# A change to a kernel

A Trainium2 kernel in Tile. Each change is traced through the code before it is run; then its result is given, and at the end why.

## The inputs

From the reference program:

~~~python
D_MODEL = 1024
BATCH = 1
SEQ = 2048
DEPTH = 1
GRID_W = 64
CTX_LEN = 256
POOL_WIDTH = 512
POOL_WINDOWS = (2, 4, 8, 16)
POOL_GROUPS = len(POOL_WINDOWS)
POOL_GROUP_DIM = POOL_WIDTH // POOL_GROUPS
MLSTM_HEADS = 4
QK_HEAD_DIM = 64
V_HEAD_DIM = 128
QK_WIDTH = MLSTM_HEADS * QK_HEAD_DIM
MLSTM_WIDTH = MLSTM_HEADS * V_HEAD_DIM
N_GATES = 4 * MLSTM_HEADS
MIX_WIDTH = POOL_WIDTH + MLSTM_WIDTH
IN_WIDTH = POOL_WIDTH + 2 * QK_WIDTH + 2 * MLSTM_WIDTH + N_GATES
CONV_W = 3
CHUNK = 64
D_FF = -(-8 * D_MODEL // (3 * 256)) * 256
EPS = 1e-6
kernel_name = 'hybrid_pool_mlstm_dit_block'
_drawn_inputs = setup_inputs
def setup_inputs(seed: int = 0) -> dict:
    key = jax.random.key(seed)
    ks = jax.random.split(key, 20)
    f32 = jnp.float32
    nrm = lambda k, shape, s: jax.random.normal(k, shape, f32) * s
    gate_i = nrm(ks[7], (DEPTH, 2 * MLSTM_HEADS), 0.1)
    gate_f = 3.0 + 3.0 * jax.random.uniform(ks[8], (DEPTH, 2 * MLSTM_HEADS), f32)
    return {
        'x': nrm(ks[0], (BATCH, SEQ, D_MODEL), 1.0),
        'c': nrm(ks[1], (BATCH, D_MODEL), 1.0),
        'ctx': nrm(ks[2], (BATCH, CTX_LEN, D_MODEL), 1.0),
        'c_ctx': nrm(ks[3], (D_MODEL,), 1.0),
        'w_ada': nrm(ks[4], (DEPTH, D_MODEL, 6 * D_MODEL), D_MODEL ** -0.5),
        'b_ada': nrm(ks[5], (DEPTH, 6 * D_MODEL), 0.02),
        'norm1': 1.0 + nrm(ks[6], (DEPTH, D_MODEL), 0.02),
        'w_in': nrm(ks[9], (DEPTH, D_MODEL, IN_WIDTH), D_MODEL ** -0.5),
        'conv_qk': nrm(ks[10], (DEPTH, CONV_W, 2 * QK_WIDTH), CONV_W ** -0.5),
        'gate_bias': jnp.concatenate([gate_i, gate_f], axis=-1),
        'pool_w': nrm(ks[11], (DEPTH, POOL_GROUPS, POOL_GROUP_DIM, POOL_GROUP_DIM), POOL_GROUP_DIM ** -0.5),
        'pool_scale': 1.0 + nrm(ks[12], (DEPTH, POOL_WIDTH), 0.02),
        'head_norm': 1.0 + nrm(ks[13], (DEPTH, MLSTM_WIDTH), 0.02),
        'w_out': nrm(ks[14], (DEPTH, MIX_WIDTH, D_MODEL), MIX_WIDTH ** -0.5),
        'norm2': 1.0 + nrm(ks[15], (DEPTH, D_MODEL), 0.02),
        'w_up': nrm(ks[16], (DEPTH, D_MODEL, 2 * D_FF), D_MODEL ** -0.5),
        'w_down': nrm(ks[17], (DEPTH, D_FF, D_MODEL), D_FF ** -0.5),
        'norm_f': 1.0 + nrm(ks[18], (D_MODEL,), 0.02),
    }
def setup_inputs(seed=0):
    import zlib
    import numpy as np
    out = dict(_drawn_inputs(seed))
    spreads = {}
    factors = {'ctx': 22.919,
     'c_ctx': 11.539,
     'norm1': 5.38,
     'pool_scale': 6.681,
     'head_norm': 64.0,
     'norm2': 14.811,
     'norm_f': 8.294}
    for name, (base, spread) in spreads.items():
        noise = np.random.default_rng([zlib.crc32(name.encode()), seed]).standard_normal(out[name].shape)
        drawn = base * np.exp(spread * noise) if base else spread * noise
        out[name] = __import__('jax').numpy.asarray(drawn.astype(out[name].dtype))
    for name, factor in factors.items():
        out[name] = (out[name] * factor).astype(out[name].dtype)
    return out
~~~

## The kernel

This version passes the check below. Parts that the changes do not touch are left out, as marked.

~~~python
from contextlib import ExitStack
import concourse.bass as bass
import concourse.tile as tile
from concourse import mybir
from concourse.masks import make_identity
from concourse._compat import with_exitstack
F32 = mybir.dt.float32
F32R = mybir.dt.float32r
BF16 = mybir.dt.bfloat16
AF = mybir.ActivationFunctionType
ALU = mybir.AluOpType
PSUM = bass.MemoryType.PSUM
DRAM = bass.MemoryType.DRAM
# ... lines 14 to 16 left out
def tile_hybrid_block(ctx: ExitStack, tc: tile.TileContext, x, c, cx, c_ctx, w_ada, b_ada, norm1, w_in, conv_qk,
                      gate_bias, pool_w, pool_scale, head_norm, w_out, norm2, w_up, w_down, norm_f, out):
    nc = tc.nc
    P = 128
    T, D = x.shape[1], x.shape[2]
    TC = cx.shape[1]
    KD = D // P
    NB = T // 512
    NCH = T // P
    NCC = TC // P
# ... lines 27 to 30 left out
    w_ada, w_in, conv_qk, pool_w, w_out, w_up, w_down = (a[0] for a in (w_ada, w_in, conv_qk, pool_w, w_out, w_up,
                                                                        w_down))
    O_Q, O_K, O_V, O_O, O_G = 512, 768, 1024, 1536, 2048
    def pool(name, bufs=1, side="left"):
        return tc.tile_pool(name=name, bufs=bufs, side=side, reuse_waits="tile")
    def psum(name, bufs):
        return tc.tile_pool(name=name, bufs=bufs, space=PSUM, reuse_waits="tile")
    def r32(ap):
        return ap.bitcast(F32)
    const = ctx.enter_context(tc.tile_pool(name="const", bufs=1))
    dram = ctx.enter_context(tc.tile_pool(name="dram", bufs=1, space=DRAM))
# ... lines 42 to 60 left out
    rwp = keep.enter_context(pool("rw", 3))
    vtp = keep.enter_context(pool("vt", 4))
    p1 = ExitStack()
    pfs = ExitStack()
    gps = pfs.enter_context(psum("gps", 1))
    tp = p1.enter_context(psum("tp", 3))
    mm = p1.enter_context(psum("mm", 4))
    ep = ExitStack()
    early = ep.enter_context(pool("early", 1, "right"))
# ... lines 70 to 79 left out
    def small_vectors():
        rows = early.tile([P, P], F32, name="rows")
        for o, n, src in ((C_BADA, 48, b_ada), (C_N1, 8, norm1), (C_N2, 8, norm2), (C_PS, 4, pool_scale),
                          (C_HN, 4, head_norm)):
            nc.scalar.dma_start(rows[o:o + n], src.rearrange("o (k p) -> (o k) p", p=P))
        nc.scalar.dma_start(rows[C_CV:C_CV + 12], conv_qk.rearrange("j (k p) -> (j k) p", p=P))
        nc.scalar.dma_start(gbias, gate_bias.to_broadcast([P, 16]))
        pv = gps.tile([P, 512], F32, name="gps")
        nc.tensor.transpose(out=pv[:, :NV], in_=rows[:NV, :], identity=ident[:NV, :NV])
        nc.vector.tensor_copy(vecs, pv[:, :NV])
    A1 = const.tile([P, 2, KD], F32, name="A1")
# ... lines 91 to 97 stand in the diff
    s_so = dram.tile([512, T], F32, name="s_so")
    s_pm = dram.tile([512, T], F32, name="s_pm")
    s_R = dram.tile([NCH, 2, 4, P], F32, name="s_R")
    s_W = dram.tile([NCH, 2, 4, P], F32, name="s_W")
    s_x1 = dram.tile([T, D], F32, name="s_x1")
    s_ha = dram.tile([2, P, 7, 4, 512], F32, name="s_ha")
    s_hb = dram.tile([2, P, 7, 4, 512], F32, name="s_hb")
    s_act = dram.tile([7, NF // 2, P, 2, 512], F32, name="s_act")
    s_t = dram.tile([4, NF // 2, P, 512], F32, name="s_t")
    s_g = dram.tile([4, D], F32, name="s_g")
    tokq = const.tile([P, 3, 2, 4, NCH], F32, name="tokq")
    wkc = const.tile([P, 2, 4, NCC], F32, name="wkc")
    decx = const.tile([P, 4, NCH], F32, name="decx")
    decc = const.tile([P, 4, NCC], F32, name="decc")
# ... lines 112 to 118 left out
    def split(src, hi, lo, eng_hi, eng_lo):
        if eng_hi is nc.scalar:
            nc.scalar.copy(hi, src)
        else:
            eng_hi.tensor_copy(hi, src)
        eng_lo.tensor_tensor(lo, src, r32(hi), op=ALU.subtract)
    def gate_chain(sp, psp, GI, GF, PP, nch, is_ctx):
# ... lines 126 to 164 left out
        for d in range(2):
            st = slice(None, None, 1 - 2 * d)
# ... lines 167 to 179 left out
        for d in range(2):
            st = slice(None, None, 1 - 2 * d)
# ... lines 182 to 193 left out
        for d in range(2):
            pp = slice(d * 64, d * 64 + 64)
            st = slice(None, None, 1 - 2 * d)
# ... lines 197 to 202 left out
        wk = sp.tile([PP, P], F32, name="wk")
        nc.scalar.activation(wk, ci, AF.Exp, bias=cols[:, 1:2])
# ... lines 205 to 223 left out
        for q, t in enumerate((ci, wk, gd)):
            nc.tensor.transpose(out=pt[:, q * P:(q + 1) * P], in_=t, identity=ident)
        fl = "p q d h c -> p (q d h c)"
        nc.vector.tensor_copy(tokq[:, 0:2].rearrange(fl), pt[:, 0:2 * P])
        nc.vector.tensor_scalar(tokq[:, 2:3].rearrange(fl), pt[:, 2 * P:3 * P], 8.0, None, op0=ALU.mult)
    ORDER = [0, 1, 4, 3, 5, 2, 6]
    TH = T // 2
    small_done = []
    def load_rows(sm, xp, src, rows):
        xs = []
        ss = sm.tile([P, 2], F32, name="ss")
        for i, r in enumerate(rows):
            xt = xp.tile([P, D], F32, name="xt")
            nc.scalar.dma_start(xt, src[r * P:(r + 1) * P, :])
            jk = sm.tile([P, D], BF16, name="jk", bufs=1)
            nc.scalar.activation(jk, xt, AF.Square, accum_out=ss[:, i:i + 1])
            xs.append(xt)
        rs = rstd_of(sm, ss, D, 2, "n")
        for i in range(2):
            nc.vector.tensor_scalar(xs[i], xs[i], rs[:, i:i + 1], None, op0=ALU.mult)
        return xs
    def turn(psp, name, xs, hb, a, b):
        for k0 in range(0, KD, 2):
            pt = psp.tile([P, 512], F32, name=name)
            for kk in range(2):
                for e in range(2):
                    o = kk * 256 + e * P
                    nc.tensor.transpose(out=pt[:, o:o + P], in_=xs[e][:, (k0 + kk) * P:(k0 + kk + 1) * P],
                                        identity=ident)
            for kk in range(2):
                k = k0 + kk
                src = pt[:, kk * 256:(kk + 1) * 256].rearrange("p (e c) -> p e c", e=2)
                dst = hb[:, 0:6:5, k] if k < 4 else hb[:, 1:3, k - 4]
                if kk:
# ... lines 258 to 263 stand in the diff
            e.tensor_tensor(v[o], v[x_], v[y_], op=ALU.subtract)
        nc.sync.dma_start(dst, hb.rearrange("p b k c -> p (b k) c"))
    gat = const.tile([P, NCH, 16], F32, name="gat")
    pn = ExitStack()
    sm = pn.enter_context(pool("p1s", 2))
    wvp = pn.enter_context(pool("wvp", 1))
    xp = pn.enter_context(pool("xp", 4))
    qp = pn.enter_context(pool("qp", 2))
    with pool("adap", 4, "right") as ap_:
        pa = [mm.tile([P, 512], F32, name="mm") for i in range(4)]
        for k in range(KD):
            for h in range(2):
                wt = ap_.tile([P, D], F32, name="wada", bufs=6)
                w_last = nc.sync.dma_start(wt, w_ada[k * P:(k + 1) * P, h * D:(h + 1) * D])
# ... lines 278 to 289 left out
        mrow = [ap_.tile([P, D], F32, name="wada", bufs=6)[0:4] for _ in range(2)]
        pt = gps.tile([P, 512], F32, name="gps")
        for m in range(4):
            o = mrow[m // 2][:, m % 2 * 512:(m % 2 + 1) * 512]
            if m % 2:
                nc.scalar.copy(o, pa[m][0:4, :])
# ... lines 296 to 301 left out
        nc.scalar.copy(mod.rearrange("p m w -> p (m w)"), pt[:, :64])
        nc.vector.tensor_tensor(mod[:, :, 0:2], mod[:, :, 0:2], mod[:, :, 2:4], op=ALU.add)
        for w in (1, 0):
            nc.vector.tensor_tensor(B1[:, w], mod[:, 0:8, w], vecs[:, C_BADA:C_BADA + 8], op=ALU.add)
            nc.vector.tensor_tensor(A1[:, w], mod[:, 8:16, w], vecs[:, C_BADA + 8:C_BADA + 16], op=ALU.add)
            nc.vector.scalar_tensor_tensor(A1[:, w], A1[:, w], 1.0, vecs[:, C_N1:C_N1 + 8], op0=ALU.add, op1=ALU.mult)
# ... lines 308 to 310 left out
    for k in range(0, KD, 2):
        st = xp.tile([P, D], F32, name="xt")
        sv = st.rearrange("p (k b c) -> p k b c", k=2, b=2)
        with tc.issue_after(w_last.ins):
            nc.sync.dma_start(st.rearrange("p (k c) -> p k c", k=2),
                              w_in[k * P:(k + 2) * P, O_V:O_V + 512].rearrange("(k p) c -> p k c", p=P))
        split(sv, wvh[:, k:k + 2, :, 0:256], wvl[:, k:k + 2, :, 0:256], nc.scalar, nc.vector)
    wgs = sm.tile([P, KD, 2, 8], F32, name="wgs", bufs=1)
    with tc.issue_after(w_last.ins):
        nc.sync.dma_start(wgs.rearrange("p k b g -> p k (b g)"),
                          w_in[:, O_G:O_G + 16].rearrange("(k p) c -> p k c", p=P))
    split(wgs, wvh[:, :, :, 256:264], wvl[:, :, :, 256:264], nc.vector, nc.vector)
    def v_chunk(q, e, gdst, dst):
# ... lines 324 to 326 left out
        for b in range(2):
# ... lines 328 to 334 left out
            if b:
                nc.scalar.copy(vst[:, 2:4, 0:128], pvv)
# ... lines 337 to 340 left out
    def gates_to(g, GI, GF, nch, doff):
        for d in range(2):
            for G, o in ((GI, 0), (GF, 8)):
                nc.vector.tensor_copy(
                    G[:, d * doff:d * doff + 4 * nch].rearrange("p (h c) -> p h c", c=nch),
# ... lines 346 to 352 stand in the diff
            ks = slice(4 * kh, 4 * kh + 4)
            split(hb[:, blk], qh[:, ks, e], ql[:, ks, e], nc.scalar, nc.gpsimd if i == 3 else nc.vector)
        return hb, (qh, ql)
    def conv_silu(y, pre, n, w, dst):
# ... lines 357 to 364 left out
    NP = NCH // 2
    with pool("ctxp", 1, "right") as cp:
        _, qc = prep_pair(xc, 1)
        xs = load_rows(sm, xp, x, pair_rows(0))
        gc_ = cp.tile([P, NCC, 16], F32, name="cgat")
        for i in range(NCC):
            v_chunk(qc, i, gc_[:, i], s_vc[i * P:(i + 1) * P, :])
# ... lines 372 to 375 left out
        gates_to(gc_, GI, GF, NCC, 32)
        gates = gate_chain(cp, gps, GI, GF, 64, NCC, True)
        next(gates)
        cur = prep_pair(xs, 0)
        for i in range(2):
# ... lines 381 to 387 stand in the diff
            pk = mm.tile([P, 512], F32, name="mm")
            pk_ = pk[:, :TC].rearrange("p (e c) -> p e c", e=2)
            for k in range(KD):
                nc.tensor.matmul(pk_, lhsT=hi[:, k], rhs=qc[0][:, k], start=(k == 0), stop=False)
# ... lines 392 to 399 left out
            nc.scalar.dma_start(s_kc[i * P:(i + 1) * P, :], cy)
        for _ in gates:
            pass
    onr = const.tile([P, P], F32R, name="onr")
    nc.vector.tensor_copy(onr, ones)
    def ada_acc(seg, n, sp, bufs=4):
# ... lines 406 to 414 left out
        ah, al = (sp.tile([P, 512], F32R, name="adaw", bufs=bufs) for _ in range(2))
        split(acc, ah, al, nc.scalar, nc.vector)
        def finish(psp, pname, **kw):
            row = sp.tile([P, 512], F32, name="adacc")[0:1]
            nc.sync.dma_start(row, b_ada[:, cs])
            ps = psp.tile([P, 512], F32, name=pname, **kw)
            nc.tensor.matmul(ps, lhsT=onr, rhs=ah, start=True, stop=False)
            nc.tensor.matmul(ps, lhsT=onr, rhs=al, start=False, stop=True)
            nc.vector.tensor_tensor(row, ps[0:1, :], row, op=ALU.add)
# ... lines 424 to 426 left out
    bpa = pB.enter_context(pool("hBa", 1, "right"))
# ... lines 428 to 430 left out
    def load_B(src, j, stp, name, bufs=3):
        t = b_tile(j)
        for k in range(4):
            st = stp.tile([P, 512], F32, name=name, bufs=bufs)
            nc.scalar.dma_start(st, src[:, ORDER[j], k])
            split(st, t[:, 0, k], t[:, 1, k], nc.scalar, nc.gpsimd if k % 2 else nc.vector)
        Btile[j] = t
    for p_ in range(NP):
        hb, q = cur
        ca, cb = pair_rows(p_)
        if p_ + 1 < NP:
            xs = load_rows(sm, xp, x, pair_rows(p_ + 1))
        v_chunk(q, 0, gat[:, ca], s_v[ca * P:(ca + 1) * P, :])
        i = p_ % 4
        sums(hb, s_ha[p_ // 4].rearrange("p b k c -> p (b k) c")[:, :, i * P:(i + 1) * P],
             (nc.vector, nc.gpsimd, nc.vector, nc.gpsimd))
        if p_ + 1 < NP:
            cur = prep_pair(xs, 0)
        v_chunk(q, 1, gat[:, cb], s_v[cb * P:(cb + 1) * P, :])
# ... lines 450 to 452 left out
    bpb = pB.enter_context(pool("hBb", 1, "right"))
    def operands(raws, wp, pool_eng=nc.gpsimd):
        A11, A12, A21, A22 = (raws[i][:, 4 * j:4 * j + 4] for i in range(2) for j in range(2))
        mem = {}
        def wsum(a, b, op, eng=nc.vector):
            t = wp[0].tile([P, 4, P], F32, name="ws", bufs=3)
            eng.tensor_tensor(t, a, b, op=op)
            return t
        def make(i):
            if i == 4:
                mem["s1"] = wsum(A21, A22, ALU.add, pool_eng)
                mem["s2"] = wsum(mem["s1"], A11, ALU.subtract)
            src = (A11 if i == 0 else A12 if i == 1 else A22 if i == 6 else mem["s2"] if i == 4 else
                   mem["s1"] if i == 3 else wsum(A11, A21, ALU.subtract, pool_eng) if i == 5 else
                   wsum(A12, mem["s2"], ALU.subtract))
            if i < 2:
                hi, lo = (vtp.tile([P, 4, P], F32R, name="vt") for _ in range(2))
            else:
                hi = wp[0].tile([P, 4, P], F32R, name="wh", bufs=5)
                lo = wp[0].tile([P, 4, P], F32R, name="wl", bufs=5)
# ... lines 473 to 486 stand in the diff
        pg = psp.tile([P, 512], F32, name="pg")
        B = Btile
        product(pa, A[0], B[0], True)
        p1_ = tmp.tile([P, 512], F32, name="p1")
        nc.scalar.copy(p1_, pa)
        yield
        product(pb, A[1], B[1], True)
        sink(0, 0, pb, p1_)
        yield
        product(pa, A[4], B[2], False)
        u2 = tmp.tile([P, 512], F32, name="u2")
        nc.scalar.copy(u2, pa)
        yield
        product(pg, A[3], B[3], True)
        p5 = tmp.tile([P, 512], F32, name="p5")
        nc.scalar.copy(p5, pg)
        yield
        product(pa, A[5], B[4], False)
        sink(1, 1, pa, p5)
        yield
        product(pg, A[2], B[5], False)
        sink(0, 1, pg, u2)
        yield
        product(pa, A[6], B[6], False)
        sink(1, 0, pa, None)
        yield
    def load_raws(srcs, other=None):
        raws = []
        for src in srcs:
            if other is not None and raws:
# ... lines 517 to 523 stand in the diff
        for n, (srcs, sink, after) in enumerate(units):
            make = operands(load_raws(srcs), [wp])
            A = {}
            for j, i in enumerate(ORDER):
# ... lines 528 to 530 left out
            for j, _ in enumerate(unit(A, psp, tmp, sink)):
                if bg and (n, j) in bg:
                    bg.pop((n, j))()
            after()
    pf = ExitStack()
    wp = pf.enter_context(pool("wp", 1))
    tmp = pf.enter_context(pool("tmp", 1))
    p1.close()
    p1 = ExitStack()
    pu_ = p1.enter_context(psum("pup", 2))
    tpp = ExitStack()
    tp = tpp.enter_context(psum("tp1", 2))
    edge = const.tile([P, 4, 2], F32, name="edge")
    def in_cols(c0):
        return [w_in[:, c0 + r * P:c0 + (r + 1) * P] for r in range(2)]
    def conv_unit(bp, half, i0):
        pre = [bp.tile([P, TH + 3], F32, name=f"pre{r}") for r in range(2)]
# ... lines 548 to 553 left out
        def sink(r, n, ps, sb):
            o = pre[r][:, 2 + n * 512:2 + (n + 1) * 512]
            if sb is None:
                nc.scalar.copy(o, ps)
            else:
                nc.vector.tensor_tensor(o, ps, sb, op=ALU.add)
# ... lines 560 to 566 stand in the diff
                    n, o, t0 = TH - 1, 1, 0
# ... lines 568 to 574 stand in the diff
            bp.tile([P, 512], F32, name="pd", bufs=3)
        icnt = bp.tile([P, 4, 2, 8], F32, name="icnt")
        for g in range(4):
            hw = 1 << g
# ... lines 579 to 582 left out
        pw = bp.tile([P, 4, P], F32, name="pw")
        nc.sync.dma_start(pw, pool_w.rearrange("g c d -> c g d"))
        pu = [bp.tile([P, 8, 80], F32, name=f"pu{i}") for i in range(2)]
# ... lines 586 to 588 left out
        def pool_mm(g, b, d):
            pq = tp.tile([P, 512], F32, name="tp")
# ... lines 591 to 593 left out
        def sink_of(g0, half):
            def sink(r, n, ps, sb):
                g, b = g0 + r, 2 * half + n
                while len(todo) >= 2:
                    pool_mm(*todo.pop(0))
# ... lines 599 to 601 left out
                ps = ps.rearrange("p (r t) -> p r t", t=64)
                if sb is None:
                    nc.scalar.copy(uu, ps)
                else:
                    nc.vector.tensor_tensor(uu, ps, sb.rearrange("p (r t) -> p r t", t=64), op=ALU.add)
                cur, n = u, 80
                for l in range(g + 1):
                    s = 1 << l
                    nxt = bp.tile([P, 8, 80], F32, name="pacc", bufs=2)
# ... lines 611 to 614 left out
                d = bp.tile([P, 512], F32, name="pd", bufs=3)
# ... lines 616 to 623 left out
                todo.append((g, b, d))
            return sink
        def after():
            pass
        def flush():
            while todo:
# ... lines 630 to 636 stand in the diff
            if so is None:
                so = tmp.tile([P, 512], F32, name="p1")
# ... lines 639 to 645 stand in the diff
        if half:
            Btile = [None] * 7
        def fetch(j):
            load_B(s_ha[half], j, wp, "hst")
        if half == 0:
            padr = ExitStack()
            adr = padr.enter_context(pool("adr2", 1))
            fins = []
            def acc(seg, n):
                return lambda: fins.append(ada_acc(seg, n, adr))
            def fin():
                fins.pop()(tp, "tp")
            with pool("cvp", 1) as bp:
                run_units([conv_unit(bp, half, i0) for i0 in (2, 0)], pu_, wp, tmp, fetch, {(1, 0): acc(3, 0)})
            with pool("gp", 1) as gp:
                GI = gp.tile([P, P], F32, name="GI")
                GF = gp.tile([P, P], F32, name="GF")
                gates_to(gat, GI, GF, NCH, 64)
                gates = gate_chain(gp, gps, GI, GF, P, NCH, False)
                step = lambda: next(gates, None)
                run_units([o_unit(tmp, half, i0) for i0 in (0, 2)], pu_, wp, tmp, fetch,
                          {(0, 0): step, (0, 2): fin, (0, 3): acc(3, 1), (0, 4): step, (1, 0): step, (1, 2): fin,
                           (1, 3): acc(4, 0), (1, 4): step})
            plp = ExitStack()
            plu = pool_units(plp.enter_context(pool("plp", 1)))
            run_units(plu(0), pu_, wp, tmp, fetch, {(0, 3): fin, (0, 4): acc(4, 1), (1, 5): fin})
# ... lines 672 to 693 stand in the diff
    sta = bpa.tile([P, 7, 4, 129], F32, name="h0")
    stb = bpa.tile([P, 7, 4, 129], F32, name="h1")
    misc = bpa.tile([P, 4096], F32, name="h2")
    stc = misc[:, 0:1032].rearrange("p (c h v) -> p c h v", c=2, h=4)
    qbd = [misc[:, 1032 + 512 * i:1544 + 512 * i].rearrange("p (t h c) -> p t h c", t=2, h=2) for i in range(2)]
# ... lines 699 to 705 stand in the diff
        kw = bp.tile([P, 4, 2, 64], F32, name="kw", bufs=2)
# ... lines 707 to 712 stand in the diff
                h = 2 * p_ + hh
                nc.tensor.matmul(pd[:, hh * 129:hh * 129 + 129], lhsT=kw[:, h].rearrange("p d c -> p (d c)"),
                                 rhs=vt[:, h, :], start=True, stop=True)
            for d in range(2):
                if dsts[d] is not None:
                    o = dsts[d][:, 2 * p_:2 * p_ + 2, :].rearrange("p h v -> p (h v)")
# ... lines 719 to 725 stand in the diff
            nc.vector.scalar_tensor_tensor(b[:, h], a[:, h], decx[:, h, k:k + 1], b[:, h], op0=ALU.mult, op1=ALU.add)
    wot = [None] * 4
    def load_wo(j):
        wot[j] = b_tile(3 + j)
        kh, n = j % 2, j // 2
        ns = slice(n * 512, (n + 1) * 512)
        g1r = bp.tile([P, 512], F32, name="g1r")
        nc.scalar.dma_start(g1r, s_g[0:1, ns].to_broadcast([P, 512]))
        for kk in range(4):
            k = 4 * kh + kk
            st = bp.tile([P, 512], F32, name="wos", bufs=2)
            nc.scalar.dma_start(st, w_out[k * P:(k + 1) * P, ns])
            if kh:
                nc.vector.scalar_tensor_tensor(st, st, vecs[:, C_HN + kk:C_HN + kk + 1], g1r, op0=ALU.mult,
                                               op1=ALU.mult)
            else:
# ... lines 742 to 777 stand in the diff
        nc.gpsimd.memset(t.rearrange("p t h c -> p (t h c)"), 0.0)
    for j in range(4):
        load_wo(j)
    pj.close()
    pf.close()
# ... lines 783 to 785 left out
    wk2 = p2.enter_context(pool("wk2", 2))
    p2m = ExitStack()
    m2 = p2m.enter_context(pool("ml2", 2))
    p2s = ExitStack()
    po = p2s.enter_context(psum("po", 1))
    pqp = p2s.enter_context(psum("pq", 1))
    pmp = p2s.enter_context(psum("pm", 3))
# ... lines 793 to 802 stand in the diff
            nc.sync.dma_start(qd[hs], sq_.rearrange("(h p) c -> p h c", p=64))
        X = rwp.tile([P, 2, 4, P], F32, name="raw")
        nc.sync.dma_start(X.rearrange("p d h j -> p (d h j)"),
                          s_R[cc:cc + 1].rearrange("o d h j -> o (d h j)").to_broadcast([P, 8 * P]))
        wb = m2.tile([P, 4, P], F32, name="wb")
        for d in range(2):
            ml_last[0] = nc.sync.dma_start(wb[d * 64:d * 64 + 64].rearrange("p h j -> p (h j)"),
                              s_W[cc, d:d + 1].rearrange("o h j -> o (h j)").to_broadcast([64, 4 * P]))
        pqk = pqp.tile([P, 512], F32, name="pqk")
        for p_ in range(2):
            nc.tensor.matmul(pqk[:, p_ * 256:(p_ + 1) * 256], lhsT=kT[:, p_, :],
# ... lines 814 to 820 stand in the diff
        Xd = X.rearrange("p d h j -> p d (h j)")
        ml_last[1] = nc.vector.tensor_tensor(Xd, Xd, pqk[:, None, :].to_broadcast([P, 2, 512]), op=ALU.mult)
        return X, wb, vt
    def ml_b(n, cc, ops):
        X, wb, vt = ops
        hm = hms[n % 3]
        hf = m2.tile([P, 4, P], F32, name="hf", bufs=1)
        rr = m2.tile([P, 2, 4], F32, name="rr")
        pt = po.tile([P, 4, 512], F32, name="po")
        for d in range(2):
            ds_ = slice(d * 64, d * 64 + 64)
            sk = cc if d == 0 else NCH - 1 - cc
            for h in range(4):
                p_, hh = divmod(h, 2)
                o = pt[:, 2 * d + p_, hh * 129:hh * 129 + 129]
                nc.tensor.matmul(o, lhsT=X[:, d, h, :], rhs=vt[:, h, :], start=True, stop=False)
                nc.tensor.matmul(o, lhsT=wb[ds_, h, :], rhs=ST(sk)[ds_, h, :], start=False, stop=True)
        hv = pt[:, :, 0:258].rearrange("p b (h v) -> p b h v", h=2)
        rv = rr.rearrange("p d (a b) -> p (d a) b", b=2)
        gv = tokq[:, 2, :, :, cc].rearrange("p d (a b) -> p (d a) b", b=2)
# ... lines 841 to 843 left out
        s4 = m2.tile([P, 4], F32, name="s4")
# ... lines 845 to 850 left out
        rs = rstd_of(m2, s4, P, 4, "h")
        nc.vector.tensor_tensor(hm, hm, rs[:, :, None].to_broadcast([P, 4, P]), op=ALU.mult)
        return hm
    def prep(cc, hm):
        csl = slice(cc * P, (cc + 1) * P)
        so = wk2.tile([P, 4, P], F32, name="so")
        nc.scalar.dma_start(so, s_so[:, csl].rearrange("(h p) c -> p h c", p=P))
        pm = wk2.tile([P, 4, P], F32, name="pmx")
        nc.scalar.dma_start(pm, s_pm[:, csl].rearrange("(h p) c -> p h c", p=P))
        xt = wk2.tile([P, D], F32, name="big", bufs=4)
        nc.scalar.dma_start(xt, x[csl, :])
        mh = wk2.tile([P, 8, P], F32R, name="mh")
        mlo = wk2.tile([P, 8, P], F32R, name="mlo")
        split(pm, mh[:, 0:4], mlo[:, 0:4], nc.scalar, nc.gpsimd)
        ptr = pmp.tile([P, 512], F32, name="pm")
        for h in range(4):
            nc.tensor.transpose(out=ptr[:, h * P:(h + 1) * P], in_=hm[:, h, :], identity=ident)
        sof = so.rearrange("p h c -> p (h c)")
# ... lines 869 to 875 stand in the diff
            ns = slice(n * 512, (n + 1) * 512)
            pt = pmp.tile([P, 512], F32, name="pm")
            for k in range(8):
                w = wot[2 * n + k // 4]
# ... lines 880 to 885 stand in the diff
        jk = wk2.tile([P, D], BF16, name="jk", bufs=1)
        nc.scalar.activation(jk, xt, AF.Square, accum_out=s1)
        rs1 = rstd_of(wk2, s1, D, 1, "x")
        nc.vector.tensor_scalar(xt, xt, rs1, None, op0=ALU.mult)
# ... lines 890 to 898 stand in the diff
    A_, H_, M_, X_ = {0: ml_a(0, order[0])}, {}, {}, {}
    for t in range(NCH + 4):
        if t + 1 < NCH:
            A_[t + 1] = ml_a(t + 1, order[t + 1])
        if t == 0:
            with tc.issue_after(ml_last[0].ins):
                nc.sync.dma_start(B2, s_g[1].rearrange("(k p) -> p k", p=P))
                nc.sync.dma_start(A2, s_g[2].rearrange("(k p) -> p k", p=P))
        if t == 2:
# ... lines 908 to 916 stand in the diff
            up0 = operands(load_raws(up_cols(0)), up_wp, nc.vector)
            A0 = {i: up0(i) for i in ORDER[:2]}
            Btile = [None] * 7
            for j in range(3):
# ... lines 921 to 927 stand in the diff
        if 0 <= m < NCH:
            M_[m] = prep(order[m], H_.pop(m))
    p2.close()
    p2s.close()
    NM = NF // 2
    with ExitStack() as pr:
        wp = pr.enter_context(pool("m_w", 1))
        up_wp[0] = wp
        fin = None
        tmp = pr.enter_context(pool("m_a", 1))
        adr = pr.enter_context(pool("m_ad", 1))
        pup = pr.enter_context(psum("pup2", 2))
        def store(i, m, half, src):
            nc.sync.dma_start(s_act[i, m, :, half], src)
# ... lines 942 to 955 left out
        def w_sums(m):
            w1, w2 = (adr.tile([P, D], F32, name="wd", bufs=2) for _ in range(2))
# ... lines 958 to 965 left out
        for half in range(2):
# ... lines 967 to 969 left out
            for ff in range(NF):
# ... lines 971 to 973 left out
                make = up0 if first else operands(load_raws(up_cols(f)), up_wp, nc.vector)
# ... lines 975 to 1007 left out
    with ExitStack() as pr:
# ... lines 1009 to 1018 left out
        def op_w(i, m):
            st = stp.tile([P, 512], F32, name="stw")
            if i < 3:
                kh, n = ((0, 0), (1, 0), (1, 1))[i]
                src = w_down[(kh * NM + m) * P:(kh * NM + m + 1) * P, n * 512:(n + 1) * 512]
            else:
                src = s_t[i - 3, m]
            nc.sync.dma_start(st, src)
            return op_split(st)
        def op_a(i, m):
            st = stp.tile([P, 2, 512], F32, name="sta")
# ... lines 1030 to 1089 left out
        for i in DORD:
# ... lines 1091 to 1099 left out
            for m in range(NM):
                W = op_w(i, m)
                st = op_a(i, m)
# ... lines 1103 to 1111 left out
            if late:
                As_ = []
                for W, m in late:
                    st = stp.tile([P, 512], F32, name="stw")
# ... lines 1116 to 1124 left out
def kernel(**inputs):
# ... lines 1126 to 1132 left out
    for name in _INS:
        a = _np.ascontiguousarray(inputs[name])
        arrays[f"in_{name}_dram"] = a
        args.append(nc.dram_tensor(f"in_{name}_dram", a.shape, _mybir.dt.from_np(a.dtype), kind="ExternalInput").ap())
    for i, (shape, dtype) in enumerate(_OUTS):
        dt = _mybir.dt.from_np(_np.dtype(dtype))
        args.append(nc.dram_tensor(f"out_{i}_dram", shape, dt, kind="ExternalOutput").ap())
# ... lines 1140 to 1144 left out
~~~

## The check

Each version is built for the chip and then run in the instruction-level simulator with its race detector on. The run must end, and the outputs must be finite and agree with the reference within bounds. A version can fail by a data race, a semaphore race, a deadlock, NaN or inf, wrong values, a read of memory that it has not written, or a refusal by the build. The simulator fills memory that was never written with NaN and refuses most reads of bytes that still belong to an earlier tile. Tile gives a tile its slot at its first write; tiles of one tag take their slots in the order in which the code first writes them, while other ready work may be reordered; a deadlock over slots is found when the kernel is built.

## Change 1, to the kernel above

~~~diff
--- before.py
+++ after.py
@@ -91,7 +91,8 @@
     B1 = const.tile([P, 2, KD], F32, name="B1")
     A2 = const.tile([P, KD], F32, name="A2")
     B2 = const.tile([P, KD], F32, name="B2")
-    s_qk = dram.tile([512, T], F32, name="s_qk")
+    s_q = dram.tile([256, T], F32, name="s_q")
+    s_k = dram.tile([256, T], F32, name="s_k")
     s_kc = dram.tile([256, TC], F32, name="s_kc")
     s_v = dram.tile([T, 516], F32, name="s_v")
     s_vc = dram.tile([TC, 516], F32, name="s_vc")
@@ -258,6 +259,7 @@
                     nc.vector.tensor_scalar(dst, src, a[:, k:k + 1], b[:, k:k + 1], op0=ALU.mult, op1=ALU.add)
                 else:
                     nc.scalar.activation(dst, src, AF.Identity, bias=b[:, k:k + 1], scale=a[:, k:k + 1])
+            yield
     def sums(hb, dst, engs):
         v = [hb[:, i].rearrange("p k c -> p (k c)") for i in range(7)]
         for e, (o, x_, y_) in zip(engs, ((3, 5, 0), (4, 2, 3), (5, 2, 5), (6, 1, 4))):
@@ -346,7 +348,8 @@
                     g[:, :, o + 4 * d:o + 4 * d + 4].rearrange("p c h -> p h c"))
     def prep_pair(xs, w):
         hb = qp.tile([P, 7, 4, P], F32, name="hb")
-        turn(tp, "tp", xs, hb, A1[:, w], B1[:, w])
+        for _ in turn(tp, "tp", xs, hb, A1[:, w], B1[:, w]):
+            pass
         qh = qp.tile([P, KD, 2, P], F32R, name="qh")
         ql = qp.tile([P, KD, 2, P], F32R, name="ql")
         for i, (blk, kh, e) in enumerate(((0, 0, 0), (1, 1, 0), (5, 0, 1), (2, 1, 1))):
@@ -381,7 +384,8 @@
             next(gates)
             st = rwp.tile([P, KD, P], F32, name="raw")
             c0 = O_K + i * P
-            nc.sync.dma_start(st, w_in[:, c0:c0 + P].rearrange("(k p) c -> p k c", p=P))
+            with tc.issue_after(w_last.ins):
+                nc.sync.dma_start(st, w_in[:, c0:c0 + P].rearrange("(k p) c -> p k c", p=P))
             hi = cp.tile([P, KD, P], F32R, name="ckh")
             lo = cp.tile([P, KD, P], F32R, name="ckl")
             split(st, hi, lo, nc.scalar, nc.vector)
@@ -473,14 +477,16 @@
             split(src, hi, lo, nc.scalar, pool_eng if i == 6 else nc.vector)
             return hi, lo
         return make
-    mm_last = [None]
+    hook = [None]
     def product(ps, A, B, first):
         ah, al = A
         for k in range(4):
             st, kw = first and k == 0, dict(skip_group_check=not first)
             nc.tensor.matmul(ps, lhsT=ah[:, k], rhs=B[:, 0, k], start=st, stop=False, **kw)
             nc.tensor.matmul(ps, lhsT=ah[:, k], rhs=B[:, 1, k], start=False, stop=False, **kw)
-            mm_last[0] = nc.tensor.matmul(ps, lhsT=al[:, k], rhs=B[:, 0, k], start=False, stop=(k == 3), **kw)
+            nc.tensor.matmul(ps, lhsT=al[:, k], rhs=B[:, 0, k], start=False, stop=(k == 3), **kw)
+            if k == 1 and hook[0]:
+                hook[0]()
     def unit(A, psp, tmp, sink):
         pa = psp.tile([P, 512], F32, name="pa")
         pb = psp.tile([P, 512], F32, name="pb", bufs=1)
@@ -517,7 +523,8 @@
                 st = other.tile([P, KD, P], F32, name="rawx")
             else:
                 st = rwp.tile([P, KD, P], F32, name="raw")
-            nc.sync.dma_start(st, src.rearrange("(k p) c -> p k c", p=P))
+            with tc.issue_after(w_last.ins):
+                nc.sync.dma_start(st, src.rearrange("(k p) c -> p k c", p=P))
             raws.append(st)
         return raws
     def run_units(units, psp, wp, tmp, fetch, bg=None):
@@ -560,7 +567,7 @@
         def after():
             for r in (0, 1):
                 i = i0 + r
-                rows = s_qk[i * P:(i + 1) * P]
+                rows = (s_q, s_k)[i // 2][i % 2 * P:(i % 2 + 1) * P]
                 y = bp.tile([P, TH + 1], F32, name="y", bufs=2)
                 if half == 0:
                     nc.gpsimd.tensor_copy(edge[:, i], pre[r][:, TH:TH + 2])
@@ -568,7 +575,7 @@
                 else:
                     n, o, t0 = TH + 1, 0, TH - 1
                 conv_silu(y[:, :n], pre[r][:, o:], n, conv_w(i), y[:, :n])
-                nc.scalar.dma_start(rows[:, t0:t0 + n], y[:, :n])
+                nc.sync.dma_start(rows[:, t0:t0 + n], y[:, :n])
         return in_cols(O_Q + i0 * P), sink, after
     def pool_units(bp):
         for _ in range(3):
@@ -630,7 +637,7 @@
                 pool_mm(*todo.pop(0))
         return lambda half: [(in_cols(0), sink_of(0, half), after),
                              (in_cols(256), sink_of(2, half), flush if half else after)]
-    last_sig = [None]
+    last_act = [None]
     def o_unit(tmp, half, i0):
         def sink(r, n, ps, so):
             b, i = 2 * half + n, i0 + r
@@ -639,7 +646,7 @@
             else:
                 nc.vector.tensor_tensor(so, ps, so, op=ALU.add)
                 ps = so
-            last_sig[0] = nc.scalar.activation(so, ps, AF.Sigmoid)
+            last_act[0] = nc.scalar.activation(so, ps, AF.Sigmoid)
             nc.scalar.dma_start(s_so[i * P:(i + 1) * P, b * 512:(b + 1) * 512], so)
         return in_cols(O_O + i0 * P), sink, lambda: None
     for half in range(2):
@@ -672,22 +679,32 @@
         else:
             run_units(plu(1), pu_, wp, tmp, fetch, {(0, 3): acc(2, 0), (1, 3): fin, (1, 4): acc(2, 1)})
             plp.close()
+            rxp = pf.enter_context(pool("rx", 1, "right"))
             with pool("cvp", 1) as bp:
                 run_units([conv_unit(bp, half, i0) for i0 in (2, 0)], pu_, wp, tmp, fetch, {(0, 3): fin})
             padr.close()
     tpp.close()
-    def dma_kv(kp, sk, sv, cc, bufs):
+    def dma_kv(kp, sk, sv, cc, bufs, vp=None):
         kT = kp.tile([P, 2, P], F32, name="kT", bufs=bufs)
         nc.sync.dma_start(kT, sk[:, cc * P:(cc + 1) * P].rearrange("(t p) c -> p t c", p=P))
-        vt = vtp.tile([P, 4, 129], F32, name="vt")
+        vt = vp.tile([P, 4, 129], F32, name="vta", bufs=2) if vp else vtp.tile([P, 4, 129], F32, name="vt")
         nc.sync.dma_start(vt.rearrange("p h v -> p (h v)"), sv[cc * P:(cc + 1) * P, :])
         return kT, vt
     pst = p1.enter_context(psum("pst", 1))
     pj = ExitStack()
     bp = pj.enter_context(pool("pja", 1))
     tmps = (tmp, bp)
+    seq = [(True, cc) for cc in range(NCC)] + [(False, cc) for i in range(NCH // 2) for cc in (i, NCH - 1 - i)]
+    todo_kv, loaded = list(seq), []
+    def load_ahead():
+        if todo_kv:
+            is_ctx, cc = todo_kv.pop(0)
+            src = (s_kc, s_vc) if is_ctx else (s_k, s_v)
+            loaded.append(dma_kv(bp, *src, cc, 3, bp if is_ctx or cc in (0, NCH - 1) else None))
+    for _ in range(2):
+        load_ahead()
     uns = [o_unit(tmps[u], 1, 2 * u) for u in range(2)]
-    makes = [operands(load_raws(u[0], o), [wp]) for u, o in zip(uns, (None, bp))]
+    makes = [operands(load_raws(u[0], o), [wp]) for u, o in zip(uns, (None, rxp))]
     As = [{}, {}]
     steps = [unit(As[u], pu_, tmps[u], uns[u][1]) for u in range(2)]
     TA, TB = (0, 1, 2, 3, 13, 14, 15), (4, 5, 6, 9, 10, 11, 12)
@@ -699,7 +716,7 @@
     hms = [misc[:, 2056 + 512 * i:2568 + 512 * i].rearrange("p (h v) -> p h v", h=4) for i in range(3)]
     def ST(k):
         return sta[:, TA.index(k)] if k in TA else stb[:, TB.index(k)] if k in TB else stc[:, k - 7]
-    def delta(kT, vt, wk, dsts):
+    def delta_a(kT, wk):
         pk = gps.tile([P, 512], F32, name="gps")
         for p_ in range(2):
             nc.tensor.transpose(out=pk[:, p_ * P:(p_ + 1) * P], in_=kT[:, p_, :], identity=ident)
@@ -707,6 +724,8 @@
         for d in range(2):
             nc.vector.tensor_tensor(kw[:, :, d, :], pk[:, 0:256].rearrange("p (h d) -> p h d", h=4),
                                     wk[d][:, :, None].to_broadcast([P, 4, 64]), op=ALU.mult)
+        return kw
+    def delta_b(kw, vt, dsts):
         for p_ in range(2):
             pd = pst.tile([P, 512], F32, name="pd", bufs=2)
             for hh in range(2):
@@ -719,7 +738,7 @@
                     if d and p_:
                         nc.vector.tensor_copy(o, pd[64:128, 0:258])
                     else:
-                        nc.scalar.copy(o, pd[d * 64:d * 64 + 64, 0:258])
+                        last_act[0] = nc.scalar.copy(o, pd[d * 64:d * 64 + 64, 0:258])
     def scan_step(k):
         a, b = ST(k), ST(k + 1)
         for h in range(4):
@@ -742,36 +761,43 @@
                 nc.gpsimd.tensor_tensor(st, st, g1r, op=ALU.mult)
             split(st, wot[j][:, 0, kk], wot[j][:, 1, kk], nc.scalar, nc.gpsimd)
     SC = bp.tile([P, NCC, 4, 129], F32, name="SC")
-    def ctx_states():
-        for cc in range(NCC):
-            kT, vt = dma_kv(bp, s_kc, s_vc, cc, 2)
-            delta(kT, vt, [wkc[:, d, :, cc] for d in range(2)], [SC[0:64, cc], SC[64:128, NCC - 1 - cc]])
+    def ctx_scan():
         for k in range(1, NCC):
             o = ST(0) if k == NCC - 1 else SC[:, k]
             for h in range(4):
                 nc.vector.scalar_tensor_tensor(o[:, h], SC[:, k - 1, h], decc[:, h, k:k + 1], SC[:, k, h],
                                                op0=ALU.mult, op1=ALU.add)
-    def pair_states(i):
-        for cc in (i, NCH - 1 - i):
-            kT, vt = dma_kv(bp, s_qk[256:512], s_v, cc, 2)
-            delta(kT, vt, [tokq[:, 1, d, :, cc] for d in range(2)],
-                  [ST(cc + 1)[0:64] if cc + 1 < NCH else None, ST(NCH - cc)[64:128] if cc > 0 else None])
-        scan_step(i)
-    for i in ORDER:
+    half_done = []
+    def chunk_step():
+        if half_done:
+            is_ctx, cc, kw, vt = half_done.pop()
+            if is_ctx:
+                delta_b(kw, vt, [SC[0:64, cc], SC[64:128, NCC - 1 - cc]])
+                if cc == NCC - 1:
+                    ctx_scan()
+            else:
+                delta_b(kw, vt, [ST(cc + 1)[0:64] if cc + 1 < NCH else None, ST(NCH - cc)[64:128] if cc > 0 else None])
+                if cc >= NCH // 2:
+                    scan_step(NCH - 1 - cc)
+        if seq:
+            is_ctx, cc = seq.pop(0)
+            kT, vt = loaded.pop(0)
+            load_ahead()
+            kw = delta_a(kT, [wkc[:, d, :, cc] if is_ctx else tokq[:, 1, d, :, cc] for d in range(2)])
+            half_done.append((is_ctx, cc, kw, vt))
+    for j, i in enumerate(ORDER):
         for u in range(2):
             for i_ in {4: (4, 3), 3: ()}.get(i, (i,)):
                 As[u][i_] = makes[u](i_)
+        if j == 2:
+            hook[0] = chunk_step
         for u in range(2):
             next(steps[u])
-        j = ORDER.index(i)
-        if j >= 2:
-            with tc.issue_after(mm_last[0].ins):
-                if j == 2:
-                    ctx_states()
-                else:
-                    pair_states(j - 3)
-    for i in range(4, NCH // 2):
-        pair_states(i)
+            if hook[0]:
+                hook[0]()
+    hook[0] = None
+    while seq or half_done:
+        chunk_step()
     for i in range(NCH // 2, NCH - 1):
         scan_step(i)
     for t in qbd:
@@ -793,10 +819,10 @@
     ml_last = [None, None]
     def ml_a(n, cc):
         csl = slice(cc * P, (cc + 1) * P)
-        kT, vt = dma_kv(m2, s_qk[256:512], s_v, cc, 2)
+        kT, vt = dma_kv(m2, s_k, s_v, cc, 2)
         qb = qbd[n % 2]
         qd = m2.tile([P, 4, P], F32, name="qd")
-        sq_ = s_qk[0:256, csl]
+        sq_ = s_q[:, csl]
         for hh in range(2):
             hs = slice(hh * 64, hh * 64 + 64)
             nc.sync.dma_start(qb[hs, :, hh, :], sq_.rearrange("(a b p) c -> b p a c", a=2, b=2)[hh])
@@ -814,7 +840,7 @@
                              rhs=qb[:, p_].rearrange("p h c -> p (h c)"), start=True, stop=True)
         nc.gpsimd.tensor_tensor(X, X, mask[:, :, None, :].to_broadcast([P, 2, 4, P]), op=ALU.add)
         nc.gpsimd.tensor_tensor(wb, wb, qd, op=ALU.mult)
-        with tc.issue_after(last_sig[0].ins):
+        with tc.issue_after(last_act[0].ins):
             for d in range(2):
                 for h in range(4):
                     nc.scalar.activation(X[:, d, h, :], X[:, d, h, :], AF.Exp, bias=tokq[:, 0, d, h, cc:cc + 1])
@@ -869,7 +895,7 @@
         nc.vector.tensor_tensor(sof, ptr, sof, op=ALU.mult)
         split(so, mh[:, 4:8], mlo[:, 4:8], nc.scalar, nc.vector)
         return xt, mh, mlo
-    def proj(cc, ops):
+    def proj(cc, ops, norm):
         xt, mh, mlo = ops
         csl = slice(cc * P, (cc + 1) * P)
         for n in range(2):
@@ -880,6 +906,8 @@
                 nc.tensor.matmul(pt, lhsT=mh[:, k], rhs=w[:, 0, k % 4], start=(k == 0), stop=False)
                 nc.tensor.matmul(pt, lhsT=mh[:, k], rhs=w[:, 1, k % 4], start=False, stop=False)
                 nc.tensor.matmul(pt, lhsT=mlo[:, k], rhs=w[:, 0, k % 4], start=False, stop=(k == 7))
+                if k % 4 == 3:
+                    next(norm, None)
             nc.vector.tensor_tensor(xt[:, ns], pt, xt[:, ns], op=ALU.add)
         nc.scalar.dma_start(s_x1[csl, :], xt)
         s1 = wk2.tile([P, 1], F32, name="s1")
@@ -890,9 +918,10 @@
         return xt
     def second_norm(pair, xs):
         hb = wk2.tile([P, 7, 4, P], F32, name="hb", bufs=1)
-        turn(pmp, "pm", xs, hb, A2, B2)
+        yield from turn(pmp, "pm", xs, hb, A2, B2)
         half, i = divmod(pair, 4)
         sums(hb, s_hb[half].rearrange("p b k c -> p (b k) c")[:, :, i * P:(i + 1) * P], [nc.vector] * 4)
+        yield
     def up_cols(f):
         return [w_up[:, o + f * P:o + (f + 1) * P] for o in (0, DFF)]
     order = [6, 7, 8, 9, 4, 5, 10, 11, 2, 3, 12, 13, 0, 1, 14, 15]
@@ -908,9 +937,10 @@
             with tc.issue_after(ml_last[1].ins):
                 nc.vector.scalar_tensor_tensor(A2, A2, 1.0, vecs[:, C_N2:C_N2 + 8], op0=ALU.add, op1=ALU.mult)
         m = t - 3
-        if m >= 0 and m % 2:
-            second_norm(order[m] // 2, [X_.pop(m - 1), X_.pop(m)])
+        norm = second_norm(order[m] // 2, [X_.pop(m - 1), X_.pop(m)]) if m >= 0 and m % 2 else iter(())
         if t == NCH:
+            for _ in norm:
+                pass
             p2m.close()
             hs0 = p2.enter_context(pool("hs0", 4))
             up_wp = [None]
@@ -921,7 +951,9 @@
                 load_B(s_hb[0], j, hs0, "hst")
         m = t - 2
         if 0 <= m < NCH:
-            X_[m] = proj(order[m], M_.pop(m))
+            X_[m] = proj(order[m], M_.pop(m), norm)
+        for _ in norm:
+            pass
         if t < NCH:
             H_[t] = ml_b(t, order[t], A_.pop(t))
         m = t - 1
~~~

### Trace

1. Hunks in order.
   - DRAM `s_qk` becomes `s_q` and `s_k`.
   - `turn` becomes a generator, drained in `prep_pair`.
   - The ctx and `load_raws` weight DMAs go under `issue_after(w_last.ins)`.
   - `mm_last` is replaced by `hook`, called at k == 1 of `product`.
   - The conv store moves from scalar to sync.
   - `last_sig` becomes `last_act`.
   - A right-side pool `rx` takes `rawx`.
   - `dma_kv` gains tag `vta` (2 slots). `kT` has 3 slots in `pja`, with loads made ahead.
   - `delta` splits into `delta_a` and `delta_b`, driven by `chunk_step`.
   - `proj` steps `norm`. `second_norm` is a generator, and the main loop drains it.

2. DRAM split. The conv store picks `(s_q, s_k)[i // 2][i % 2 * P:...]`. Values i = 0, 1 go to `s_q` rows 0 and 128; i = 2, 3 go to `s_k` rows 0 and 128. Old rows 256:512 are therefore all of `s_k`, and `sq_ = s_q[:, csl]` has the 256 rows its rearranges need. Columns: half 0 stores from t0 = 0 for 1023, half 1 from 1023 for 1025, giving 2048. The printed readers use the new names.

3. Store on sync. It is a plain float32 SBUF-to-DRAM copy, legal there. The Trainium skill's DMA page says two DMAs on one queue are not ordered by the queue, so the `s_k` reads need the write's semaphore. Both are tile accesses, and Tile places that wait from the write-read dependency.

4. `issue_after(w_last.ins)`. `w_last` is the last `wada` load, on sync, traced before `ctxp` and every `load_raws`. An edge from a later sync DMA to an earlier one closes no cycle unless `w_last` needs a raw tile. Its slot comes from tag `wada`, freed by the adaLN work, which reads no `raw`.

5. `rx` and stacks. It enters `pf` on the right above `hBa` and `hBb`. On the left, `cvp` and `adr2` still close last-in first-out, then `pja` opens and closes before `pf.close()`. `rawx` is one tile (`other is not None and raws`), 8*128*4 = 4096 bytes. `pja` loses 4096, and gains 1024 for a third `kT` and about 4128 for `vta`. Overall growth is near 5 KB in the pja stage and 4 KB in the second cvp stage. The total cannot be formed, because const tiles are left out; some risk of a refusal stays.

6. Hook counts. `hook[0]` is set at j = 2. Each `next(steps[u])` calls it once inside `product` and once after, so two units over j = 2..6 give 20 calls. `seq` has 2 + 16 = 18 entries, and draining takes 19 calls. The last `delta_b` (cc = 8) is call 19, in u1's final product; call 20 finds both lists empty. The `while` loop does nothing.

7. Load-ahead. Two loads are made first. Step k pops k, loads k+2, then runs `delta_a(k)`. Live `kT` tiles are k, k+1, k+2: three slots, and k-1 was read out a step earlier. `loaded` has an entry at all 18 pops, since `todo_kv` holds the same list.

8. Can `vta` deadlock? Its four tiles are ctx0, ctx1, cc0, cc15 over 2 slots. Step 0 traces cc0's vt write before step 1's `delta_b(ctx0)`, which frees the slot. The write must be scheduled after those matmuls. They need `kw`, made by `delta_a(ctx0)` from `kT` and vt loaded first, and `pd` slots. Between them on TensorE stands the rest of `product(pa, A[4], B[2])`, whose raws were loaded by earlier sync DMAs and whose B tiles came earlier on scalar. None reads cc0. Likewise cc15 waits for `delta_b(ctx1)`, which needs `delta_a(ctx1)` and not cc15. No cycle appears; the cost is delay only.

9. Tag `vt`, four slots. It is used by the i = 0 operands (4), the i = 1 operands (4, both consumed at j = 1), then cc1, cc14 and on. At step k, `delta_b(k-1)` precedes `load_ahead`, so at most three are live. Releases run in step with the writes.

10. PSUM in the hooked stage: `pa` 2, `pb` 1, `pg` 2, `gps` 1, `pd` 2, eight banks. The hook puts transposes and start=True matmuls inside an open accumulation. Does a start clear its bits? The PSUM page of the Trainium skill gives the zero region as the one bank written; `gps` and `pd` are other banks than `pa`/`pg`. The partial sum keeps its bits.

11. State buffers. `sta` reuses `h0`, `stb` `h1`, `misc` `h2`. The first ST write is ctx_scan at the third call, inside u1's j = 2 product: `ST(0)` in `sta`. `B[0]` was last read at j = 0. `B[2]` is still being read, but `misc` is first written through `ST(7)` by cc = 6, entry 14, around j = 5. `ST(4)` in `stb` comes after `B[1]`'s reads at j = 1.

12. Scan order. cc0 gives `ST(1)[0:64]`, cc15 gives `ST(1)[64:128]`, then `scan_step(0)`; `ST(0)` came from `ctx_scan`. Middle: cc3 and cc12 fill `ST(4)`, then `scan_step(3)`. Last: cc7 and cc8 fill `ST(8)`, then `scan_step(7)`. The tail runs 8..14. `ST(16)` is None for cc0 and cc15. In ctx, `SC` slots 0 and 1 have both halves before `ctx_scan`, run when cc == 1.

13. `last_act` ends as u1's sigmoid or a delta copy, both on ScalarE and both before `ml_a`, so its edges point backward. The removed `mm_last` edges were scheduling only; data waits come from tile accesses.

14. Norm. `turn` yields 4 times and `second_norm` once more. `proj` calls `next` at k = 3, 7 for n = 0, 1: 4 times. `sums` runs in the drain after `proj`. In tag `pm` (3 slots), pt0, turn0, turn1 fill three; pt1 needs one of them freed, pt0's by its add or a turn tile's by its evacuation; each turn tile is evacuated within its own segment. The banks differ, so the `proj` accumulation is not disturbed.

15. Tiles of tag `big`: before `prep` at iteration t, X(t-4), X(t-3), M(t-2) are live, and `prep` takes the fourth after the drain. Generator arguments are popped at creation. First norm is t = 4, after A2 at t = 2. At t = 16, m = 13, order[13] = 1, pair 0: its `s_hb[0]` slice must be traced before `load_B(s_hb[0], ...)`, and the new `for _ in norm` in that branch does so. At t = 18, m = 15, `proj` is skipped and the later drain runs it.

16. Weighing. No lost order, missing write or shape error follows. The riskiest new access is cc0's `vta` load traced ahead of the reader that frees its slot; it closes because `delta_b(kw, vt, ...)` for ctx0 depends only on earlier loads. The remaining doubt is the unsummed SBUF space and builder handling of that slot. The forecast is a pass.

Verdict before the run: it passes the check (chance of passing: 84 in 100).

### Result

The version passed the check.

## Why change 1 passed

A near version produced NaN or inf:

~~~text
NonfiniteError: s_hb_122 has 16384 nan elements, 25%
~~~

From that version to this one (the hunks that bear on the fault; 15 others are left out):

~~~diff
--- before.py
+++ after.py
@@ -919,4 +940,6 @@
         norm = second_norm(order[m] // 2, [X_.pop(m - 1), X_.pop(m)]) if m >= 0 and m % 2 else iter(())
         if t == NCH:
+            for _ in norm:
+                pass
             p2m.close()
             hs0 = p2.enter_context(pool("hs0", 4))
~~~

The easiest break was at t = 16. `second_norm` is now a generator, so creating it writes nothing; its `sums` call stores to `s_hb` only when it is stepped to the end. There m = 13 and order[13] = 1, so it is pair 0, whose columns are 0:128 of `s_hb[0]`. The same branch then calls `load_B(s_hb[0], j, hs0, "hst")` for j = 0..2. The added `for _ in norm: pass` under `if t == NCH:` traces those stores before the loads, so Tile sees a read after a write and places the wait.

The near version lacks that drain. Its load reads `src[:, ORDER[j], k]`, a 128 by 512 block of 65536 elements. The missing pair covers 128 by 128 = 16384 of them, exactly the 25% in the message. The other three pairs of half 0 were stored in earlier iterations. In the kernel before the change, the plain call `second_norm(...)` ran to its end before `if t == NCH:`.

The deciding rule comes from the code and the check: Tile derives order from traced accesses, and unwritten memory is filled with NaN. The message names the tensor, not the reading load; the counts point to that load.

On a chip. No chip run of this version is shown, and a pass in the simulator leaves that open.

The trace in hindsight. The forecast was right. Step 15 decided it: it found pair 0 at t = 16 and named the drain that must come before `load_B(s_hb[0], ...)`. Recounted and holding: 20 hook calls against 19 needed, three live `kT` tiles, eight PSUM banks, four `next` calls per `proj`. Step 13 left "u1's sigmoid or a delta copy" open; the last `sink` runs after call 19, so it is the sigmoid. Step 16 ranked the `vta` load as riskiest, while the near failure was in the norm drain. Step 5's total and step 11's mapping of `B[0]`, `B[1]`, `B[2]` to `h0`, `h1`, `h2` rested on left-out lines. The pass settles the space doubt and the build-time doubt over the `vta` slot.

To carry over. When a function that writes a buffer becomes a generator, find for each later reader the line that runs it to the end, above all in a special branch that reads before the general drain.
